# A change to a kernel

A Trainium2 kernel in raw Bass. Each change is traced through the code before it is run; then its result is given, and at the end why.

## The inputs

From the reference program:

~~~python
D_MODEL = 1024
BATCH = 1
SEQ = 512
DEPTH = 2
N_A_LAYERS = DEPTH // 2
N_B_LAYERS = DEPTH - N_A_LAYERS
HEAD_DIM = 64
ROPE_DIMS = HEAD_DIM // 4
ROPE_THETA = 500000.0
NORM_EPS = 1e-5
Q_BLOCK = 128
DIFF_HEADS = 6
DIFF_V_DIM = 2 * HEAD_DIM
DIFF_QK_WIDTH = DIFF_HEADS * 2 * HEAD_DIM
DIFF_V_WIDTH = DIFF_HEADS * DIFF_V_DIM
MEM_TOKENS = 256
MEM_HEADS = 4
MEM_Q_WIDTH = MEM_HEADS * HEAD_DIM
DIL_GROUPS = ((128, 1), (512, 4), (2048, 16))
DIL_HEADS = 12
DIL_BLOCK = 128
DIL_QK_WIDTH = len(DIL_GROUPS) * DIL_HEADS * HEAD_DIM
A_IN_WIDTH = 2 * DIFF_QK_WIDTH + DIFF_V_WIDTH + MEM_Q_WIDTH
B_IN_WIDTH = DIL_QK_WIDTH + MEM_Q_WIDTH
MIX_OUT_WIDTH = DIFF_V_WIDTH + MEM_Q_WIDTH
PEER_HEADS = 8
PEER_N_KEYS = 128
PEER_N_EXPERTS = PEER_N_KEYS ** 2
PEER_TOPK = 16
PEER_QUERY_DIM = 256
PEER_HALF = PEER_QUERY_DIM // 2
PEER_CHUNK = 128
kernel_name = "hybrid_diffattn_dilated_peer_yoco"
_drawn_inputs = setup_inputs
def setup_inputs(seed: int = 0) -> dict:
    key = jax.random.key(seed)
    ks = jax.random.split(key, 18)
    f32 = jnp.float32
    def nrm(k, shape, scale):
        return jax.random.normal(k, shape, f32) * scale
    def gain(k, shape):
        return 1.0 + 0.02 * jax.random.normal(k, shape, f32)
    D = D_MODEL
    return {
        "x": nrm(ks[0], (BATCH, SEQ, D), 1.0),
        "mem": nrm(ks[1], (BATCH, MEM_TOKENS, D), 1.0),
        "norm_mix": gain(ks[2], (DEPTH, D)),
        "a_w_in": nrm(ks[3], (N_A_LAYERS, D, A_IN_WIDTH), D ** -0.5),
        "a_lambda": nrm(ks[4], (N_A_LAYERS, 4, HEAD_DIM), 0.1),
        "a_subln": gain(ks[5], (N_A_LAYERS, DIFF_V_DIM)),
        "b_w_in": nrm(ks[6], (N_B_LAYERS, D, B_IN_WIDTH), D ** -0.5),
        "norm_mem": gain(ks[7], (DEPTH, D)),
        "w_mem_kv": nrm(ks[8], (DEPTH, D, 2 * MEM_Q_WIDTH), D ** -0.5),
        "w_out": nrm(ks[9], (DEPTH, MIX_OUT_WIDTH, D), MIX_OUT_WIDTH ** -0.5),
        "norm_ffn": gain(ks[10], (DEPTH, D)),
        "peer_wq": nrm(ks[11], (DEPTH, D, PEER_HEADS * PEER_QUERY_DIM), D ** -0.5),
        "peer_keys": nrm(ks[12], (DEPTH, PEER_HEADS, 2, PEER_N_KEYS, PEER_HALF), PEER_HALF ** -0.5),
        "peer_u": nrm(ks[13], (DEPTH, PEER_N_EXPERTS, D), D ** -0.5),
        "peer_v": nrm(ks[14], (DEPTH, PEER_N_EXPERTS, D), PEER_TOPK ** -0.5),
        "shared_norm": gain(ks[15], (D,)),
        "shared_w_kv": nrm(ks[16], (D, 2 * DIL_QK_WIDTH), D ** -0.5),
        "final_norm": gain(ks[17], (D,)),
    }
def setup_inputs(seed=0):
    import zlib
    import numpy as np
    out = dict(_drawn_inputs(seed))
    spreads = {}
    factors = {'a_lambda': 3.219,
     'norm_mem': 7.605,
     'shared_norm': 7.251,
     'final_norm': 8.28,
     'a_subln': 2.968,
     'norm_ffn': 2.975}
    for name, (base, spread) in spreads.items():
        noise = np.random.default_rng([zlib.crc32(name.encode()), seed]).standard_normal(out[name].shape)
        drawn = base * np.exp(spread * noise) if base else spread * noise
        out[name] = jnp.asarray(drawn.astype(out[name].dtype))
    for name, factor in factors.items():
        out[name] = (out[name] * factor).astype(out[name].dtype)
    return out
~~~

## The kernel

This version passes the check below. Parts that the changes do not touch are left out, as marked.

~~~python
import math
from contextlib import ExitStack
import numpy as np
import concourse.bass as bass
from concourse import mybir
F32 = mybir.dt.float32
F32R = mybir.dt.float32r
BF16 = mybir.dt.bfloat16
U32 = mybir.dt.uint32
ALU = mybir.AluOpType
ACT = mybir.ActivationFunctionType
AX = mybir.AxisListType
ds = bass.ds
P = 128
D = 1024
S = 512
M = 256
HD = 64
KC = D // P
TT = S // P
MT = M // P
# ... lines 22 to 33 left out
HEADS = 8
# ... lines 35 to 37 left out
HC = 2
CH = 2 * HC
# ... lines 40 to 57 left out
    def sb(self, name, shape, dt=F32):
        return self.ctx.enter_context(self.nc.sbuf_tensor(f"{self.name}_{name}", shape, dt))
# ... lines 60 to 81 left out
def rstd_stage(nc, name, src, width, out):
    n_src = len(src)
    with Stage(nc, name) as st:
        junk = st.sb("junk", [P, width])
        ssq = st.sb("ssq", [P, n_src])
        squared, meaned, rooted, done = [st.sem(s) for s in ("squared", "meaned", "rooted", "done")]
        with nc.Block() as block:
            @block.vector
            def _(dve):
# ... lines 91 to 96 left out
                dve.tensor_scalar(ssq[:, :], ssq[:, :], 1.0 / width, EPS, ALU.mult, ALU.add).then_inc(meaned, 1)
# ... lines 98 to 104 left out
def turn_stage(nc, name, ident, parts, out, gain):
    out_hi, out_lo = out
    n_part = len(parts)
    with Stage(nc, name) as st:
        rowscaled = any(p[1] is not None for p in parts)
        scaled = st.sb("scaled", [P, n_part, KC * P]) if rowscaled else None
        bank = st.ps("bank", [P, 4, 512])
        rows_ready, turned, hi_ready, moved = [st.sem(s) for s in ("rows_ready", "turned", "hi_ready", "moved")]
        def moves(f):
# ... lines 114 to 116 left out
        with nc.Block() as block:
            @block.tensor
            def _(pe):
                for f in range(KC):
# ... lines 121 to 127 left out
                    last.then_inc(turned, 1)
            @block.scalar
            def _(act):
                for f in range(KC):
                    act.wait_ge(turned, f + 1)
                    for hi, _, fr in moves(f):
                        last = act.activation(hi, fr, ACT.Copy, scale=1.0 if gain(f) is None else gain(f))
                    last.then_inc(hi_ready, 1)
            @block.vector
            def _(dve):
# ... lines 138 to 140 left out
                for f in range(KC):
                    dve.wait_ge(hi_ready, f + 1)
                    for hi, lo, fr in moves(f):
                        last = dve.scalar_tensor_tensor(out=lo, in0=fr, scalar=1.0 if gain(f) is None else gain(f),
                                                        in1=hi.bitcast(F32), op0=ALU.mult, op1=ALU.subtract)
                    last.then_inc(moved, 1)
                dve.wait_ge(moved, KC)
def feature_proj_stage(nc, name, w_dram, first, n_tiles, h, cols, out, rope=None):
    turns = n_tiles // 2
    h_hi, h_lo = h
    with Stage(nc, name) as st:
        w = st.sb("w", [P, 2, KC, P])
        w_hi = st.sb("w_hi", [P, 2, KC, P], F32R)
        w_lo = st.sb("w_lo", [P, 2, KC, P], F32R)
        bank = st.ps("bank", [P, 2, 512])
        w_loaded = [st.sem(f"w_loaded{u}") for u in range(2)]
        hi_ready, lo_ready, summed, bank_free = [
            st.sem(s) for s in ("hi_ready", "lo_ready", "summed", "bank_free")]
        if rope:
            cos, sin, swap = rope
# ... lines 161 to 164 left out
        def flat(t, u):
            return t[:, u, :, :].rearrange("p k f -> p (k f)")
        with nc.Block() as block:
            @block.sync
            def _(sp):
                for u in range(2):
                    sp.dma_start(w[:, u, :, :], w_dram[first + u]).then_inc(w_loaded[u], 16)
                if turns > 1:
                    with sp.Fori(1, turns) as i:
                        for u in range(2):
                            sp.wait_ge(lo_ready, i * 2 + (u - 1))
# ... lines 176 to 178 left out
            def _(act):
                with act.Fori(0, turns) as i:
                    for u in range(2):
                        act.wait_ge(w_loaded[u], i * 16 + 16)
                        act.wait_ge(summed, i * 2 + (u + 1))
                        act.activation(flat(w_hi, u), flat(w, u), ACT.Copy).then_inc(hi_ready, 1)
            @block.gpsimd
            def _(pool):
                with pool.Fori(0, turns) as i:
                    for u in range(2):
                        pool.wait_ge(hi_ready, i * 2 + (u + 1))
                        pool.tensor_tensor(flat(w_lo, u), flat(w, u), flat(w_hi, u).bitcast(F32),
                                           ALU.subtract).then_inc(lo_ready, 1)
            @block.tensor
            def _(pe):
                pe.sem_inc(summed, 2)
                def product(i, u):
                    pe.wait_ge(lo_ready, i * 2 + (u + 1))
                    pe.wait_ge(bank_free, i * 2 + (u + 1))
                    for k in range(KC):
                        for s, (a, b) in enumerate(((w_hi, h_hi), (w_lo, h_hi), (w_hi, h_lo))):
# ... lines 200 to 202 left out
                def swap_product(i, u):
                    pe.wait_ge(sin_ready, i * 2 + (u + 1))
                    pe.wait_ge(rot_done, i * 2 + (u + 1))
                    pe.matmul(rbank[:, u, 0:cols], swap[:, :], tsin[:, u, 0:cols],
# ... lines 207 to 223 left out
            def _(dve):
# ... lines 225 to 227 left out
                def halves(i, u):
                    dve.wait_ge(summed, i * 2 + (u + 3))
                    dve.wait_ge(rot_done, i * 2 + (u + 1))
                    dve.tensor_tensor(tsin[:, u, 0:cols], bank[:, u, 0:cols], sin[:, 0:cols],
                                      ALU.mult).then_inc(sin_ready, 1)
                    dve.tensor_tensor(tcos[:, u, 0:cols], bank[:, u, 0:cols], cos[:, 0:cols],
# ... lines 234 to 256 left out
def token_proj_stage(nc, name, w_dram, first, n_chunks, cw, lhs, out, add=False):
# ... lines 258 to 260 left out
    with Stage(nc, name) as st:
        w = st.sb("w", [P, 2, KC, cw])
        w_hi = st.sb("w_hi", [P, 2, KC, cw], F32R)
        w_lo = st.sb("w_lo", [P, 2, KC, cw], F32R)
        bank = st.ps("bank", [P, 4, 512])
        w_loaded = [st.sem(f"w_loaded{u}") for u in range(2)]
        hi_ready, lo_ready, summed, moved = [st.sem(s) for s in ("hi_ready", "lo_ready", "summed", "moved")]
        def piece(t, c, s):
            return t[:, c % 2, s * KS:(s + 1) * KS, :].rearrange("p k f -> p (k f)")
        with nc.Block() as block:
            @block.sync
            def _(sp):
                for c in range(n_chunks):
                    if c >= 2:
                        sp.wait_ge(lo_ready, (c - 1) * NS)
                    sp.dma_start(w[:, c % 2, :, :], w_dram[first + c]).then_inc(w_loaded[c % 2], 16)
            @block.scalar
            def _(act):
                for c in range(n_chunks):
# ... lines 280 to 282 left out
                    for s in range(NS):
                        act.activation(piece(w_hi, c, s), piece(w, c, s), ACT.Copy).then_inc(hi_ready, 1)
            @block.gpsimd
            def _(pool):
                for c in range(n_chunks):
                    for s in range(NS):
                        pool.wait_ge(hi_ready, c * NS + s + 1)
                        pool.tensor_tensor(piece(w_lo, c, s), piece(w, c, s), piece(w_hi, c, s).bitcast(F32),
                                           ALU.subtract).then_inc(lo_ready, 1)
            @block.tensor
            def _(pe):
                for c in range(n_chunks):
                    for t in range(tiles):
                        n = c * tiles + t
                        if n >= 4:
                            pe.wait_ge(moved, n - 3)
                        for k in range(KC):
                            if t == 0 and k % KS == 0:
                                pe.wait_ge(lo_ready, c * NS + k // KS + 1)
                            for s, (a, b) in enumerate(((0, w_hi), (0, w_lo), (1, w_hi))):
                                mm = pe.matmul(bank[:, n % 4, 0:cw], lhs[t](c, k, a), b[:, c % 2, k, :],
                                               start=(k == 0 and s == 0), stop=(k == KC - 1 and s == 2))
                        mm.then_inc(summed, 1)
            @block.vector
            def _(dve):
                for c in range(n_chunks):
                    for t in range(tiles):
                        n = c * tiles + t
                        dve.wait_ge(summed, n + 1)
                        to = out(t, c)
                        if add:
                            dve.tensor_tensor(to, bank[:, n % 4, 0:cw], to, ALU.add).then_inc(moved, 1)
                        else:
                            dve.tensor_copy(to, bank[:, n % 4, 0:cw]).then_inc(moved, 1)
def attention_stage(nc, name, ident, units, width, vw, neg_lam=None):
    diff = neg_lam is not None
    n_units = len(units)
    with Stage(nc, name) as st:
        e = st.sb("e", [P, 2, 2, 512])
        eT = st.sb("eT", [P, 2, 768 if not diff else 512])
        comb = st.sb("comb", [P, 2, 512]) if diff else None
        stat = st.sb("stat", [P, 2, 8])
        s_ps = st.ps("s_ps", [P, 2, 2, 512])
        t_ps = st.ps("t_ps", [P, 2, 512])
        o_ps = st.ps("o_ps", [P, 2, 512])
        scored, maxed, biased, exped, mixed, turned, t_moved, valued, o_moved, own = [
            st.sem(s) for s in ("scored", "maxed", "biased", "exped", "mixed", "turned", "t_moved",
# ... lines 330 to 335 stand in the diff
                def scores(n):
                    if n >= 2:
                        pe.wait_ge(exped, n - 1)
                    for col, q, k, mask in units[n][0]:
                        b, c0, w = col // 512, col % 512, k.shape[-1]
                        to = s_ps[:, n % 2, b, c0:c0 + w]
                        mm = pe.matmul(to, q, k, start=True, stop=mask is None, skip_group_check=True)
                        if mask is not None:
                            m, off, idb = mask
                            mm = pe.matmul(s_ps[:, n % 2, b, c0 + off:c0 + off + m.shape[-1]], idb, m,
                                           start=False, stop=True, skip_group_check=True)
                    mm.then_inc(scored, 1)
# ... lines 348 to 354 stand in the diff
                            e[:, n % 2, b // 4, (b % 4) * P:(b % 4 + 1) * P]
# ... lines 356 to 362 stand in the diff
                    for b, v in enumerate(blocks):
                        mm = pe.matmul(o_ps[:, n % 2, 0:vw], eT[:, n % 2, b * P:(b + 1) * P], v,
                                       start=(b == 0), stop=(b == len(blocks) - 1))
                    mm.then_inc(valued, 1)
                scores(0)
                for n in range(n_units):
                    if n + 1 < n_units:
                        scores(n + 1)
                    if n:
                        outputs(n - 1)
                    values(n)
                outputs(n_units - 1)
            @block.scalar
            def _(act):
                def move_turned(n):
# ... lines 378 to 386 stand in the diff
                        act.wait_ge(mixed if diff else turned, n - 1)
                    w = n_cols(n)
                    if diff:
                        for p in range(2):
                            ins = act.activation(e[:, n % 2, p, 0:w], s_ps[:, n % 2, p, 0:w], ACT.Exp,
                                                 bias=stat[:, n % 2, 2 + p:3 + p], scale=SCALE,
                                                 accum_out=stat[:, n % 2, 4 + p:5 + p])
                    else:
                        ins = act.activation(
                            e[:, n % 2, :, :].rearrange("p a b -> p (a b)")[:, 0:w],
                            s_ps[:, n % 2, :, :].rearrange("p a b -> p (a b)")[:, 0:w], ACT.Exp,
                            bias=stat[:, n % 2, 2:3], scale=SCALE, accum_out=stat[:, n % 2, 4:5])
                    ins.then_inc(exped, 1)
                    if n:
                        move_turned(n - 1)
                move_turned(n_units - 1)
# ... lines 403 to 408 stand in the diff
                                      ALU.mult).then_inc(o_moved, 1)
                for n in range(n_units):
                    w = n_cols(n)
                    dve.wait_ge(scored, n + 1)
                    if diff:
                        dve.tensor_reduce(stat[:, n % 2, 0:2], s_ps[:, n % 2, :, 0:w], AX.X, ALU.max).then_inc(maxed, 1)
                    else:
                        dve.tensor_reduce(stat[:, n % 2, 0:1],
                                          s_ps[:, n % 2, :, :].rearrange("p a b -> p (a b)")[:, 0:w],
                                          AX.X, ALU.max).then_inc(maxed, 1)
                    dve.wait_ge(maxed, n + 1)
                    k = 2 if diff else 1
                    if n >= 2:
# ... lines 422 to 427 stand in the diff
                    dve.wait_ge(exped, n + 1)
                    step(dve.reciprocal(stat[:, n % 2, 6:6 + k], stat[:, n % 2, 4:4 + k]))
                    if diff:
                        step(dve.scalar_tensor_tensor(out=stat[:, n % 2, 7:8], in0=stat[:, n % 2, 4:5],
                                                      scalar=neg_lam, in1=stat[:, n % 2, 7:8],
                                                      op0=ALU.mult, op1=ALU.mult))
                        if n >= 2:
                            dve.wait_ge(turned, n - 1)
# ... lines 436 to 441 stand in the diff
    with Stage(nc, "lam") as st:
        junk = st.sb("junk", [P, HD])
        dots = st.sb("dots", [P, 2])
        dotted, exped, own = st.sem("dotted"), st.sem("exped"), st.sem("own")
        with nc.Block() as block:
            @block.vector
            def _(dve):
                for n in range(2):
                    dve.tensor_tensor_reduce(junk[:, :], lam_rows[:, 2 * n * HD:(2 * n + 1) * HD],
                                             lam_rows[:, (2 * n + 1) * HD:(2 * n + 2) * HD], 1.0, 0.0,
                                             ALU.mult, ALU.add, dots[:, n:n + 1]).then_inc(dotted, 1)
                    dve.wait_ge(dotted, n + 1)
                dve.wait_ge(exped, 1)
                step = Steps(dve, own)
                step(dve.tensor_tensor(neg_lam, dots[:, 1:2], dots[:, 0:1], ALU.subtract))
                step(dve.tensor_scalar(neg_lam, neg_lam, -LAMBDA_INIT, None, ALU.add))
            @block.scalar
            def _(act):
                act.wait_ge(dotted, 2)
                act.activation(dots[:, :], dots[:, :], ACT.Exp).then_inc(exped, 1)
def subln_stage(nc, o, gain, gain_out):
    with Stage(nc, "subln") as st:
        sq = st.sb("sq", [P, TT, DIFF_HEADS * P])
        ss = st.sb("ss", [P, TT * DIFF_HEADS])
        own, meaned, rooted = st.sem("own"), st.sem("meaned"), st.sem("rooted")
        with nc.Block() as block:
            @block.vector
            def _(dve):
                step = Steps(dve, own)
                view = o[:, :, 0:DIFF_HEADS * P]
                step(dve.tensor_tensor(sq[:, :, :], view, view, ALU.mult))
                for t in range(TT):
                    step.mark(dve.tensor_reduce(ss[:, t * DIFF_HEADS:(t + 1) * DIFF_HEADS],
                                                sq[:, t, :].rearrange("p (h c) -> p h c", c=P), AX.X, ALU.add))
                step(dve.tensor_scalar(gain_out, gain, 1.0 - LAMBDA_INIT, None, ALU.mult))
                dve.tensor_scalar(ss[:, :], ss[:, :], 1.0 / P, EPS, ALU.mult, ALU.add).then_inc(meaned, 1)
                dve.wait_ge(rooted, 1)
                step(dve.reciprocal(ss[:, :], ss[:, :]))
                for t in range(TT):
                    for h in range(DIFF_HEADS):
                        n = t * DIFF_HEADS + h
                        step.mark(dve.tensor_scalar(o[:, t, h * P:(h + 1) * P], o[:, t, h * P:(h + 1) * P],
                                                    ss[:, n:n + 1], None, ALU.mult))
                step.wait()
            @block.scalar
            def _(act):
                act.wait_ge(meaned, 1)
                act.activation(ss[:, :], ss[:, :], ACT.Sqrt).then_inc(rooted, 1)
class Hidden:
    def __init__(self, st, x_hi, x_lo, u_dram, h_dram, first):
        self.x_hi, self.x_lo, self.u_dram, self.h_dram, self.first = x_hi, x_lo, u_dram, h_dram, first
        self.raw = st.sb("u_raw", [P, 2, HC, KC, P])
        self.hi = st.sb("u_hi", [P, 2, HC, KC, P], F32R)
        self.lo = st.sb("u_lo", [P, 2, HC, KC, P], F32R)
        self.h_sb = st.sb("h_sb", [P, 2, HC, S])
        self.h_ps = st.ps("h_ps", [P, HC, 512])
        self.loaded = [st.sem(f"u_loaded{u}") for u in range(2)]
# ... lines 499 to 510 stand in the diff
        sp.wait_ge(self.gelued, m * (2 * HC) + HC * (u + 2))
        sp.dma_start(self.h_dram[ds(m + self.first // 2, 1), :, HC * u:HC * (u + 1), :]
                     .rearrange("o i b t -> (o i) b t"), self.h_sb[:, u, :, :]).then_inc(self.stored[u], 16)
    def stored_all(self, sp, chunks):
        for u in range(2):
            sp.wait_ge(self.stored[u], 16 * (chunks // 2 + 1))
    def prime_scalar(self, act):
        act.sem_inc(self.gelued, HC)
        for u in range(2):
            act.sem_inc(self.stored[u], 16)
# ... lines 521 to 527 stand in the diff
        for b in blocks:
# ... lines 529 to 537 stand in the diff
        steps = [(b, k, s) for b in range(HC) for k in range(KC) for s in range(3)]
# ... lines 539 to 547 stand in the diff
            mm = pe.matmul(self.h_ps[:, b, :], w[:, u, b, k, :], mv[:, k, :], start=(k == 0 and s == 0), stop=last)
            if last:
                mm.then_inc(self.hidden, 1)
def route_stage(nc, name, ident, iota16, keysT, qT, routeT, experts):
    HP = 2 * HEADS
    PER = NK // HC // 2 // TT
    HM = PER // 2
    HK = HEADS * TOPK
    with Stage(nc, name) as st:
        q_tile = st.sb("q_tile", [P, HP, P])
        sc = st.sb("sc", [P, HP, NK])
        rest = st.sb("rest", [P, HP, NK])
        best = st.sb("best", [P, HP, TOPK])
        best_at = st.sb("best_at", [P, HP, TOPK], U32)
        best_f = st.sb("best_f", [P, HP, TOPK])
        cand = sc[:, :, :].rearrange("p (h a) n -> p h (a n)", a=2)
        crest = rest[:, :, :].rearrange("p (h a) n -> p h (a n)", a=2)
        top = st.sb("top", [P, HEADS, TOPK])
        top_at = st.sb("top_at", [P, HEADS, TOPK], U32)
        pos = st.sb("pos", [P, 2, HK], U32)
        pos_f = st.sb("pos_f", [P, 2, HK])
        hit = rest[:, :, :].rearrange("p a (b c) -> p (a b) c", c=TOPK)
        pick = st.sb("pick", [P, 2, HK])
        shifted = st.sb("shifted", [P, HEADS, TOPK])
        gate = st.sb("gate", [P, HEADS, TOPK])
        gsum = st.sb("gsum", [P, HEADS])
        idle = st.sb("idle", [P, 1])
        s_ps = st.ps("s_ps", [P, 4, 512])
        t_ps = st.ps("t_ps", [P, 512])
        q_loaded, scored, moved, own, shift_done, exped, routed, turned, done = [
            st.sem(s) for s in ("q_loaded", "scored", "moved", "own", "shift_done", "exped", "routed",
                                "turned", "done")]
        hid = Hidden(st, *experts, 0)
        with nc.Block() as block:
            @block.sync
            def _(sp):
                def load_q(t):
                    sp.dma_start(q_tile[:, :, :], qT[:, :, ds(t * P, P)]).then_inc(q_loaded, 16)
# ... lines 586 to 593 left out
                sp.dma_start(q_tile[:, :, :], qT[:, :, 0:P]).then_inc(q_loaded, 16)
                for u in range(2):
                    sp.dma_start(hid.raw[:, u, :, :, :], hid.u_dram[u]).then_inc(hid.loaded[u], 16)
# ... lines 597 to 606 left out
            def _(pe):
                hid.prime_tensor(pe)
                with pe.Fori(0, TT) as t:
# ... lines 610 to 620 left out
                    pe.transpose(t_ps[:, 0:P], pick[:, 0, :], ident[:, :])
                    pe.transpose(t_ps[:, P:2 * P], pick[:, 1, :], ident[:, :])
                    pe.transpose(t_ps[:, 2 * P:3 * P], gate[:, :, :].rearrange("p h k -> p (h k)"),
                                 ident[:, :]).then_inc(turned, 1)
            @block.scalar
            def _(act):
                hid.prime_scalar(act)
                act.sem_inc(moved, 1)
                def turn(t, last):
                    act.wait_ge(scored, t + 1)
                    act.wait_ge(done, t + 1)
                    for b in range(4):
                        ins = act.activation(sc[:, 4 * b:4 * b + 4, :].rearrange("p h n -> p (h n)"),
                                             s_ps[:, b, :], ACT.Copy)
# ... lines 635 to 647 left out
            def _(dve):
# ... lines 649 to 653 left out
                def top16(n, val, at, src, left):
# ... lines 655 to 657 left out
                    for r in range(n):
                        step.mark(dve.max_index(at[:, r, 0:8], val[:, r, 0:8], src[:, r, :]))
# ... lines 660 to 664 left out
                    for r in range(n):
                        step.mark(dve.max_index(at[:, r, 8:16], val[:, r, 8:16], left[:, r, :]))
                    settled()
                with dve.Fori(0, TT) as t:
# ... lines 669 to 681 left out
                    dve.tensor_tensor(shifted[:, :, :], top[:, :, :],
                                      top[:, :, 0:1].broadcast_to([P, HEADS, TOPK]),
                                      ALU.subtract).then_inc(shift_done, 1)
                    flat = top_at[:, :, :].rearrange("p h k -> p (h k)")
                    step.mark(dve.tensor_scalar(pos[:, 0, :], flat, 4, None, ALU.logical_shift_right))
                    step(dve.tensor_scalar(pos[:, 1, :], flat, TOPK - 1, None, ALU.bitwise_and))
# ... lines 688 to 705 left out
                    dve.wait_ge(turned, t + 1)
                    dve.tensor_scalar(routeT[:, :, ds(t * P, P)],
                                      t_ps[:, 0:3 * P].rearrange("p (a b) -> p a b", b=P), 1.0, None,
                                      ALU.mult).then_inc(done, 1)
def gate_stage(nc, name, iota_row, routeT, g_dram, experts):
    BATCH = 8
    SLOTS = 2 * BATCH
    PARTS = TB // 4 // 2
    with Stage(nc, name) as st:
# ... lines 715 to 721 left out
        bank = st.ps("bank", [P, 4, 512])
# ... lines 723 to 725 left out
        hid = Hidden(st, *experts, NK // HC // 2)
        with nc.Block() as block:
            @block.vector
            def _(dve):
                step = Steps(dve, own)
                step(dve.tensor_copy(gate_hi[:, :], routeT[:, 2, :]))
                step(dve.tensor_tensor(gate_lo[:, :], routeT[:, 2, :], gate_hi[:, :].bitcast(F32), ALU.subtract))
                wide = [P, BATCH, NK]
                iota = iota_row[:, :].unsqueeze(1).broadcast_to(wide)
                with dve.Fori(0, S // SLOTS) as i:
                    for u in range(2):
                        t = i * SLOTS + u * BATCH
                        at = slice(u * BATCH, (u + 1) * BATCH)
# ... lines 739 to 743 left out
                        dve.tensor_tensor(rows[:, at, :], iota, per_token(routeT[:, 0, ds(t, BATCH)]), ALU.is_equal)
                        dve.wait_ge(equal, i * 2 + (u + 1))
                        dve.tensor_tensor(cols_hi[:, at, :], cols_eq[:, u, :, :],
                                          per_token(gate_hi[:, ds(t, BATCH)].bitcast(F32)), ALU.mult)
                        dve.tensor_tensor(cols_lo[:, at, :], cols_eq[:, u, :, :],
# ... lines 749 to 771 left out
            def _(act):
# ... lines 773 to 776 left out
                def move(pair, b, q):
                    act.wait_ge(multiplied, pair * (2 * TB) + (b * TB + 4 * q + 4 + SLOTS))
                    act.activation(gbuf[b][:, :, 4 * q:4 * q + 4].rearrange("p j t -> p t j"),
                                   bank[:, q % 4, :].rearrange("p (t j) -> p t j", j=NK), ACT.Copy).then_inc(moved, 1)
                def block_of_tokens(pair, b, last):
                    act.wait_ge(stored[b], pair * 16 + 16)
                    for u in range(2):
                        if u == 0 or not last:
                            hid.split_hi(act, pair * 2 + (b + u), (u + 1) % 2)
                        for q in range(PARTS):
                            move(pair, b, u * PARTS + q)
                            if q % (PARTS // HC) == PARTS // HC - 1:
                                b_done = q // (PARTS // HC)
# ... lines 790 to 797 left out
            def _(sp):
# ... lines 799 to 806 left out
                for u in range(2):
                    sp.dma_start(hid.raw[:, u, :, :, :], hid.u_dram[hid.first + u]).then_inc(hid.loaded[u], 16)
# ... lines 809 to 816 left out
def expert_stage(nc, name, v_dram, h_dram, g_dram, x):
    HALF = D // 2
    with Stage(nc, name) as st:
        v_raw = st.sb("v_raw", [P, 2, CH, D])
        v_hi = st.sb("v_hi", [P, 2, CH, D], F32R)
        v_lo = st.sb("v_lo", [P, 2, CH, D], F32R)
        w_raw = st.sb("w_raw", [P, 2, CH, S])
        g_sb = st.sb("g_sb", [P, 2, NTB, CH, TB])
        w_hi = st.sb("w_hi", [P, 2, CH, S], F32R)
        w_lo = st.sb("w_lo", [P, 2, CH, S], F32R)
        bank = st.ps("bank", [P, TT, 2, 512])
        v_loaded, h_loaded, g_loaded = [[st.sem(f"{s}_loaded{c}") for c in range(2)] for s in "vhg"]
        v_hi_ready, v_lo_ready, weighted, w_hi_ready, w_lo_ready, valued, added = [
            st.sem(s) for s in ("v_hi_ready", "v_lo_ready", "weighted", "w_hi_ready", "w_lo_ready",
                                "valued", "added")]
        def flat(t, u):
            return t[:, u, :, :].rearrange("p b d -> p (b d)")
        with nc.Block() as block:
            @block.sync
            def _(sp):
                def load(m, u, wait):
                    if wait:
                        sp.wait_ge(w_lo_ready, m * 2 + (u - 1))
                    sp.dma_start(w_raw[:, u, :, :], h_dram[ds(m * 2 + u, 1)]
                                 .rearrange("o i b t -> (o i) b t")).then_inc(h_loaded[u], 16)
                    sp.dma_start(g_sb[:, u, :, :, :], g_dram[:, 0:NTB, ds((m * 2 + u) * CH, CH), :])\
                        .then_inc(g_loaded[u], 16)
                    if wait:
                        sp.wait_ge(v_lo_ready, m * (2 * CH) + (u - 1) * CH)
                    sp.dma_start(v_raw[:, u, :, :], v_dram[ds(m * 2 + u, 1)]
                                 .rearrange("o i b d -> (o i) b d")).then_inc(v_loaded[u], 16)
                for u in range(2):
                    load(0, u, False)
                with sp.Fori(1, NCH // 2) as m:
                    for u in range(2):
                        load(m, u, True)
            @block.scalar
            def _(act):
# ... lines 855 to 865 stand in the diff
                    for u in range(2):
                        for b in range(CH):
                            pool.wait_ge(v_hi_ready, m * (2 * CH) + (u * CH + b + 1))
                            pool.tensor_tensor(v_lo[:, u, b, :], v_raw[:, u, b, :], v_hi[:, u, b, :].bitcast(F32),
                                               ALU.subtract).then_inc(v_lo_ready, 1)
            @block.vector
            def _(dve):
                with dve.Fori(0, NCH // 2) as m:
                    for u in range(2):
                        dve.wait_ge(h_loaded[u], m * 16 + 16)
                        dve.wait_ge(g_loaded[u], m * 16 + 16)
                        h = w_raw[:, u, :, :].rearrange("p b (n t) -> p b n t", t=TB)
                        dve.tensor_tensor(h, h, g_sb[:, u, :, :, :].rearrange("p n b t -> p b n t"),
                                          ALU.mult).then_inc(weighted, 1)
                        dve.wait_ge(w_hi_ready, m * 2 + (u + 1))
                        dve.tensor_tensor(flat(w_lo, u), flat(w_raw, u), flat(w_hi, u).bitcast(F32),
                                          ALU.subtract).then_inc(w_lo_ready, 1)
                dve.wait_ge(valued, NCH + 2)
                for t in range(TT):
                    to = x[:, t, :]
                    dve.tensor_tensor(to, bank[:, t, :, :].rearrange("p a b -> p (a b)"), to,
                                      ALU.add).then_inc(added, 1)
                dve.wait_ge(added, TT)
            @block.tensor
            def _(pe):
                pe.sem_inc(valued, 2)
                def chunk(m, u, first=False, last=False):
                    pe.wait_ge(w_lo_ready, m * 2 + (u + 1))
                    for b in range(CH):
                        pe.wait_ge(v_lo_ready, m * (2 * CH) + (u * CH + b + 1))
                        for t in range(TT):
                            for s, (w, v) in enumerate(((w_hi, v_hi), (w_hi, v_lo), (w_lo, v_hi))):
                                for half in range(2):
                                    mm = pe.matmul(bank[:, t, half, :], w[:, u, b, t * P:(t + 1) * P],
                                                   v[:, u, b, half * HALF:(half + 1) * HALF],
                                                   start=first and b == 0 and s == 0,
                                                   stop=last and b == CH - 1 and s == 2)
                    mm.then_inc(valued, 1)
# ... lines 904 to 927 left out
def trunk(nc, a, out):
    with ExitStack() as ctx:
        def sb(name, shape, dt=F32):
            return ctx.enter_context(nc.sbuf_tensor(name, shape, dt))
# ... lines 932 to 935 left out
        swap = sb("swap", [P, P])
        cos = sb("cos", [P, S])
        sin = sb("sin", [P, S])
# ... lines 939 to 953 left out
        with Stage(nc, "start") as st:
            wide = st.sb("wide", [P, P])
            lam_rows = st.sb("lam_rows", [P, 4 * HD])
            narrow("first", wide, [
                (x[:, :, :], a["x"][0].rearrange("(t p) d -> p t d", p=P)),
                (ident[:, :], a["c_ident"]), (iota_row[:, :], a["c_iota"]),
                (swap[:, :], a["c_swap"]), (cos[:, :], a["c_cos"]), (sin[:, :], a["c_sin"]),
# ... lines 961 to 973 left out
        def memory_attention(layer, o, q_memT):
            with Stage(nc, f"mem{layer}") as st:
# ... lines 976 to 978 left out
                kT = st.sb("kT", [P, MT, M])
# ... lines 980 to 985 left out
                feature_proj_stage(nc, f"m{layer}k", a[f"w_mem_k{layer}"], 0, 2, mem, M, kT)
                token_proj_stage(nc, f"m{layer}v", a[f"w_mem_v{layer}"], 0, 1, M, token_tiles(mem, MT),
                                 lambda t, c: v[:, t, :])
                units = []
                for h in range(MEM_HEADS):
                    r0 = (h % 2) * HD
                    for t in range(TT):
                        units.append((
                            [(0, q_memT[r0:r0 + HD, h // 2, t * P:(t + 1) * P], kT[r0:r0 + HD, h // 2, :], None)],
                            [v[:, b, h * HD:(h + 1) * HD] for b in range(MT)],
                            o[:, t, D - M + h * HD:D - M + (h + 1) * HD]))
                attention_stage(nc, f"m{layer}a", ident, units, M, HD)
        def mix_out(layer, o, gain, strided):
            with Stage(nc, f"out{layer}") as st:
                oT = pair(st, "oT")
                def columns(t):
                    def at(f):
                        if not strided:
                            return None
                        if f < DIL_HEADS * HD // P:
                            return [p[:, f, t::DIL] for p in oT]
                        return [p[:, f, t * P:(t + 1) * P] for p in oT]
                    return at
                turn_stage(nc, f"o{layer}t", ident, [(o[:, t, :], None, columns(t)) for t in range(TT)], oT, gain)
                token_proj_stage(nc, f"o{layer}w", a[f"w_out{layer}"], 0, 2, 512, token_tiles(oT, TT),
                                 lambda t, c: x[:, t, c * 512:(c + 1) * 512], add=True)
        def peer(layer):
            with Stage(nc, f"peer{layer}") as st:
                routeT = st.sb("routeT", [P, 3, S])
                h = pair(st, "x")
                experts = (h[0], h[1], a[f"u{layer}"], h_dram)
                x_to_h(f"f{layer}", G_FFN0 + layer, h)
                with Stage(nc, f"rt{layer}") as st2:
                    qT = st2.sb("qT", [P, 2 * HEADS, S])
                    keysT = st2.sb("keysT", [P, 2 * HEADS, NK])
                    load_stage(nc, f"p{layer}l", [(keysT[:, :, :], a[f"keys{layer}"])])
                    feature_proj_stage(nc, f"p{layer}q", a[f"w_peer_q{layer}"], 0, 2 * HEADS, h, S, qT)
                    route_stage(nc, f"p{layer}r", ident, iota_row[:, 0:TOPK], keysT, qT, routeT, experts)
                gate_stage(nc, f"p{layer}g", iota_row, routeT, g_dram, experts)
            expert_stage(nc, f"p{layer}e", a[f"v{layer}"], h_dram, g_dram, x)
        with Stage(nc, "layer0") as st:
            o = st.sb("o", [P, TT, D])
# ... lines 1028 to 1041 stand in the diff
                units = []
                for h in range(NA):
                    for t in range(TT):
                        n = (t + 1) * P
                        units.append((
                            [(512 * p, qT[p * HD:(p + 1) * HD, h, t * P:(t + 1) * P],
                              kT[p * HD:(p + 1) * HD, h, 0:n], (causal[:, :], t * P, ident_b[:, :]))
                             for p in range(2)],
                            [v[:, b, h * P:(h + 1) * P] for b in range(t + 1)],
                            o[:, t, h * P:(h + 1) * P], n))
                attention_stage(nc, "aa", ident, units, None, P, neg_lam[:, :])
                subln_stage(nc, o, subln[:, 0:1], subln[:, 1:2])
            memory_attention(0, o, q_memT)
            mix_out(0, o, lambda f: subln[:, 1:2] if f < NA else None, False)
        peer(0)
        with Stage(nc, "layer1") as st:
            q_memT = st.sb("q_memT", [P, MT, S])
            NT = 3 * DIL_HEADS * HD // P
            with Stage(nc, "dil") as st2:
                kT = st2.sb("kT", [P, NT, S])
                v = st2.sb("v", [P, TT, NT * P])
                def value_tiles(h):
                    return [lambda c, k, part, t=t: h[part][:, k, t * P:(t + 1) * P] if c < 2
                            else h[part][:, k, t::DIL] for t in range(TT)]
                with Stage(nc, "kv_in") as st3:
                    h = pair(st3, "h")
                    x_to_h("sh", G_SHARED, h)
                    feature_proj_stage(nc, "sk", a["w_shared_k"], 0, NT, h, S, kT, (cos, sin, swap))
                    token_proj_stage(nc, "sv", a["w_shared_v"], 0, 6, 384, value_tiles(h),
                                     lambda t, c: v[:, t, c * 384:(c + 1) * 384])
                qT = st2.sb("qT", [P, NT, S])
                with Stage(nc, "q_in") as st3:
                    h = pair(st3, "h2")
                    x_to_h("b1", G_MIX1, h, again=True)
                    feature_proj_stage(nc, "bq", a["w_b_feat"], 0, NT, h, S, qT, (cos, sin, swap))
                    feature_proj_stage(nc, "bm", a["w_b_feat"], NT, MT, h, S, q_memT)
                o_dil = st2.sb("o_dil", [P, TT, DIL_HEADS * HD])
                masks = st2.sb("masks", [P, DIL, S + 2 * P], BF16)
# ... lines 1080 to 1082 left out
                units = []
                for h in range(DIL_HEADS):
                    for r in range(DIL):
                        segs, blocks = [], []
                        for g in range(3):
                            f, r0 = (g * DIL_HEADS + h) // 2, (h % 2) * HD
                            q = qT[r0:r0 + HD, f, r::DIL]
                            hv = (g * DIL_HEADS + h) * HD
                            if g == 0:
                                segs.append((0, q, kT[r0:r0 + HD, f, :], (masks[:, r, 0:S], 0, ident_b[:, :])))
                                blocks += [v[:, b, hv:hv + HD] for b in range(TT)]
                            else:
                                col = S + (g - 1) * P
                                segs.append((col, q, kT[r0:r0 + HD, f, r::DIL],
                                             (masks[:, r, col:col + P], 0, ident_b[:, :])))
                                blocks.append(v[:, r, hv:hv + HD])
                        units.append((segs, blocks, o_dil[:, r, h * HD:(h + 1) * HD]))
                attention_stage(nc, "ba", ident, units, S + 2 * P, HD)
# ... lines 1101 to 1110 left out
def shape_constants():
# ... lines 1112 to 1115 left out
    cos = np.ones((P, S), f4)
    sin = np.zeros((P, S), f4)
    swap = np.zeros((P, P), f4)
    for h in range(P // HD):
        for d in range(half):
            lo, hi = h * HD + d, h * HD + half + d
            cos[lo] = cos[hi] = np.cos(ang[:, d])
            sin[lo] = sin[hi] = np.sin(ang[:, d])
            swap[lo, hi] = 1.0
            swap[hi, lo] = -1.0
# ... lines 1126 to 1133 left out
    return {
        "c_ident": np.eye(P, dtype=f4),
        "c_iota": np.tile(np.arange(P, dtype=f4)[None, :], (P, 1)), "c_swap": swap, "c_cos": cos, "c_sin": sin,
        "c_causal": causal.astype(f4), "c_masks": masks,
    }
def layouts(inp):
# ... lines 1140 to 1148 left out
    r = {
# ... lines 1150 to 1155 left out
        "w_a_feat": feat(np.concatenate([a_w[:, 0:2 * dq], a_w[:, 3 * dq:]], axis=1)),
# ... lines 1157 to 1159 left out
    for l in range(2):
# ... lines 1161 to 1165 left out
        r[f"u{l}"] = inp["peer_u"][l].reshape(NK, NK // HC, HC, KC, P).transpose(1, 4, 2, 3, 0)
# ... lines 1167 to 1179 left out
~~~

## The check

Each version is built for the chip and then run in the instruction-level simulator with its race detector on. The run must end, and the outputs must be finite and agree with the reference within bounds. A version can fail by a data race, a semaphore race, a deadlock, NaN or inf, wrong values, a read of memory that it has not written, or a refusal by the build. The simulator fills memory that was never written with NaN and refuses most reads of bytes that still belong to an earlier tile.

## Change 1, to the kernel above

~~~diff
--- before.py
+++ after.py
@@ -330,6 +330,13 @@
                                 "valued", "o_moved", "own")]
         def n_cols(n):
             return units[n][3] if diff else width
+        def movers(n):
+            w = len(units[n][1]) * P
+            return 4 * P if split else w, w
+        def turned_cols(lo, hi):
+            return t_ps[:, :, :].rearrange("p a b -> p (a b)")[:, lo:hi]
+        split = not diff and width > 4 * P
+        moves = 2 if split else 1
         with nc.Block() as block:
             @block.tensor
             def _(pe):
@@ -348,7 +355,7 @@
                 def values(n):
                     pe.wait_ge(mixed if diff else exped, n + 1)
                     if n >= 1:
-                        pe.wait_ge(t_moved, n)
+                        pe.wait_ge(t_moved, moves * n)
                     blocks = units[n][1]
                     for b in range(len(blocks)):
                         fr = comb[:, n % 2, b * P:(b + 1) * P] if diff else \
@@ -356,7 +363,7 @@
                         mm = pe.transpose(t_ps[:, b // 4, (b % 4) * P:(b % 4 + 1) * P], fr, ident[:, :])
                     mm.then_inc(turned, 1)
                 def outputs(n):
-                    pe.wait_ge(t_moved, n + 1)
+                    pe.wait_ge(t_moved, moves * (n + 1))
                     if n >= 2:
                         pe.wait_ge(o_moved, n - 1)
                     blocks = units[n][1]
@@ -378,9 +385,8 @@
                     act.wait_ge(turned, n + 1)
                     if n >= 2:
                         act.wait_ge(valued, n - 1)
-                    w = len(units[n][1]) * P
-                    act.activation(eT[:, n % 2, 0:w], t_ps[:, :, :].rearrange("p a b -> p (a b)")[:, 0:w],
-                                   ACT.Copy).then_inc(t_moved, 1)
+                    cut = movers(n)[0]
+                    act.activation(eT[:, n % 2, 0:cut], turned_cols(0, cut), ACT.Copy).then_inc(t_moved, 1)
                 for n in range(n_units):
                     act.wait_ge(biased, n + 1)
                     if n >= 2:
@@ -403,6 +409,12 @@
             @block.vector
             def _(dve):
                 step = Steps(dve, own)
+                def move_turned(n):
+                    dve.wait_ge(turned, n + 1)
+                    if n >= 2:
+                        dve.wait_ge(valued, n - 1)
+                    cut, w = movers(n)
+                    dve.tensor_copy(eT[:, n % 2, cut:w], turned_cols(cut, w)).then_inc(t_moved, 1)
                 def finish(n):
                     dve.wait_ge(valued, n + 1)
                     dve.tensor_scalar(units[n][2], o_ps[:, n % 2, 0:vw], stat[:, n % 2, 6:7], None,
@@ -422,6 +434,8 @@
                         dve.wait_ge(exped, n - 1)
                     dve.tensor_scalar(stat[:, n % 2, 2:2 + k], stat[:, n % 2, 0:k], -SCALE, None,
                                       ALU.mult).then_inc(biased, 1)
+                    if n and split:
+                        move_turned(n - 1)
                     if n >= 2:
                         finish(n - 2)
                         dve.wait_ge(o_moved, n - 1)
@@ -436,6 +450,8 @@
                         dve.scalar_tensor_tensor(out=comb[:, n % 2, 0:w], in0=e[:, n % 2, 1, 0:w],
                                                  scalar=stat[:, n % 2, 7:8], in1=e[:, n % 2, 0, 0:w],
                                                  op0=ALU.mult, op1=ALU.add).then_inc(mixed, 1)
+                if split:
+                    move_turned(n_units - 1)
                 for n in range(max(0, n_units - 2), n_units):
                     finish(n)
 def lambda_stage(nc, lam_rows, neg_lam):
@@ -499,12 +515,11 @@
         self.stored = [st.sem(f"h_stored{u}") for u in range(2)]
         self.hi_ready, self.lo_ready, self.hidden, self.gelued = [
             st.sem(s) for s in ("hi_ready", "lo_ready", "hidden", "gelued")]
-    def flat(self, t, u):
-        return t[:, u, :, :, :].rearrange("p b k i -> p (b k i)")
+    def flat(self, t, u, b):
+        return t[:, u, b, :, :].rearrange("p k i -> p (k i)")
     def load(self, sp, m, u, wait=True):
         if wait:
-            sp.wait_ge(self.hi_ready, m * 2 + (u - 1))
-            sp.wait_ge(self.lo_ready, m * 2 + (u - 1))
+            sp.wait_ge(self.lo_ready, m * (2 * HC) + HC * (u - 1))
         sp.dma_start(self.raw[:, u, :, :, :], self.u_dram[ds(m * 2 + (self.first + u), 1)]
                      .rearrange("o p b k i -> (o p) b k i")).then_inc(self.loaded[u], 16)
     def store(self, sp, m, u):
@@ -521,7 +536,8 @@
     def split_hi(self, act, m, u):
         act.wait_ge(self.loaded[u], m * 16 + 16)
         act.wait_ge(self.hidden, m * (2 * HC) + HC * (u + 1))
-        act.activation(self.flat(self.hi, u), self.flat(self.raw, u), ACT.Copy).then_inc(self.hi_ready, 1)
+        for b in range(HC):
+            act.activation(self.flat(self.hi, u, b), self.flat(self.raw, u, b), ACT.Copy).then_inc(self.hi_ready, 1)
     def gelu(self, act, m, u, blocks=range(HC)):
         if blocks[0] == 0:
             act.wait_ge(self.stored[u], m * 16 + 16)
@@ -529,9 +545,10 @@
             act.wait_ge(self.hidden, m * (2 * HC) + (HC * (u + 2) + b + 1))
             act.activation(self.h_sb[:, u, b, :], self.h_ps[:, b, :], ACT.Gelu).then_inc(self.gelued, 1)
     def split_lo(self, pool, m, u):
-        pool.wait_ge(self.hi_ready, m * 2 + (u + 1))
-        pool.tensor_tensor(self.flat(self.lo, u), self.flat(self.raw, u), self.flat(self.hi, u).bitcast(F32),
-                           ALU.subtract).then_inc(self.lo_ready, 1)
+        for b in range(HC):
+            pool.wait_ge(self.hi_ready, m * (2 * HC) + (HC * u + b + 1))
+            pool.tensor_tensor(self.flat(self.lo, u, b), self.flat(self.raw, u, b),
+                               self.flat(self.hi, u, b).bitcast(F32), ALU.subtract).then_inc(self.lo_ready, 1)
     def prime_tensor(self, pe):
         pe.sem_inc(self.hidden, 2 * HC)
     def product(self, pe, m, u, part, parts):
@@ -539,9 +556,8 @@
         n = len(steps) // parts
         for at in range(part * n, (part + 1) * n):
             b, k, s = steps[at]
-            if at == 0:
-                pe.wait_ge(self.lo_ready, m * 2 + (u + 1))
             if k == 0 and s == 0:
+                pe.wait_ge(self.lo_ready, m * (2 * HC) + (HC * u + b + 1))
                 pe.wait_ge(self.gelued, m * (2 * HC) + (HC * u + b + 1))
             w, mv = ((self.hi, self.x_hi), (self.lo, self.x_hi), (self.hi, self.x_lo))[s]
             last = k == KC - 1 and s == 2
@@ -855,11 +871,11 @@
                 with act.Fori(0, NCH // 2) as m:
                     for u in range(2):
                         act.wait_ge(valued, m * 2 + (u + 1))
+                        act.wait_ge(weighted, m * 2 + (u + 1))
+                        act.activation(flat(w_hi, u), flat(w_raw, u), ACT.Copy).then_inc(w_hi_ready, 1)
                         act.wait_ge(v_loaded[u], m * 16 + 16)
                         for b in range(CH):
                             act.activation(v_hi[:, u, b, :], v_raw[:, u, b, :], ACT.Copy).then_inc(v_hi_ready, 1)
-                        act.wait_ge(weighted, m * 2 + (u + 1))
-                        act.activation(flat(w_hi, u), flat(w_raw, u), ACT.Copy).then_inc(w_hi_ready, 1)
             @block.gpsimd
             def _(pool):
                 with pool.Fori(0, NCH // 2) as m:
@@ -1028,14 +1044,13 @@
             q_memT = st.sb("q_memT", [P, MT, S])
             NA = DIFF_HEADS
             with Stage(nc, "diff") as st2:
-                qT = st2.sb("qT", [P, NA, S])
-                kT = st2.sb("kT", [P, NA, S])
+                qkT = st2.sb("qkT", [P, 2 * NA, S])
+                qT, kT = qkT[:, 0:NA, :], qkT[:, NA:, :]
                 v = st2.sb("v", [P, TT, NA * P])
                 with Stage(nc, "a_in") as st3:
                     h = pair(st3, "h")
                     x_to_h("a0", G_MIX0, h)
-                    feature_proj_stage(nc, "aq", a["w_a_feat"], 0, NA, h, S, qT, (cos, sin, swap))
-                    feature_proj_stage(nc, "ak", a["w_a_feat"], NA, NA, h, S, kT, (cos, sin, swap))
+                    feature_proj_stage(nc, "aqk", a["w_a_feat"], 0, 2 * NA, h, S, qkT, (cos, sin, swap))
                     feature_proj_stage(nc, "am", a["w_a_feat"], 2 * NA, MT, h, S, q_memT)
                     token_proj_stage(nc, "av", a["w_a_tok"], 0, 2, 384, token_tiles(h, TT),
                                      lambda t, c: v[:, t, c * 384:(c + 1) * 384])
~~~

### Trace

1. Hunks, in order.
 - Attention helpers: `movers`, `turned_cols`, `split`, `moves`.
 - `values` and `outputs`: waits on `t_moved` scaled by `moves`.
 - ACT `move_turned`: copies `t_ps` to `eT` only up to `cut`.
 - DVE: new `move_turned`, called in the unit loop after `biased` and once after the loop.
 - `Hidden`: `flat` takes `b`; `hi_ready` and `lo_ready` count blocks; the loader's `hi_ready` wait is removed; `product` waits per block.
 - `expert_stage`: ACT makes `w_hi` before `v_hi`.
 - Layer 0: `qkT` holds q and k, filled by one projection "aqk" of 12 tiles.

2. Helper values. With `neg_lam` given, `not diff` is false and short-circuits, so `width=None` is never compared; `moves` is 1. Memory attention has width 256: `split` false, `cut = w = 256`. For "ba", width is 512 + 256 = 768: `split` true, `moves` 2. Blocks are 4 for g == 0 plus 2, so w = 768 and `cut` = 512. `4 * P if split else w, w` parses as a pair. `split` is assigned before `movers` is called. For the two unsplit calls, the column ranges and counts are the old ones.

3. Do the two movers collide in PSUM? `t_ps` is [P, 2, 512] fp32, 2 KiB per bank. ACT reads columns 0..511, bank 0; DVE reads 512..767, bank 1. The Trainium skill's PSUM page makes the hazard one bank and quadrant shared by two engines at once; these are different banks. PE's transposes of unit n wait `t_moved >= 2n`, so both earlier reads are complete. The destinations `eT[..., 0:512]` and `eT[..., 512:768]` are disjoint and lie in a 768-column tile. DVE takes one fp32 PSUM input and writes fp32 SBUF, which is legal.

4. Can mixed increments meet a `t_moved` wait? Suspicion: ACT runs ahead and supplies two increments while DVE supplies none. ACT's move n waits `turned >= n + 1`, raised by `values(n)`, which first waits `t_moved >= 2n`. Therefore neither mover can increment for n before both have finished n-1. For n = 1 the wait is 2: the only possible increments are ACT(0) and DVE(0). For n = 5 it is 10, again all ten existing increments. `outputs(n)` waits 2n + 2 before `values(n + 1)` is issued, so the same set must meet it. No odd value is awaited. Two engines do increment unordered, but every wait needs both.

5. Does DVE's earlier blocking point close a cycle? DVE trip n waits `scored >= n + 1`, produces `biased`, then waits `turned >= n` for move n-1.
 - n = 1: PE issues scores(0), scores(1), values(0); values(0) needs `exped >= 1`, obtained after DVE's trip 0. DVE proceeds.
 - n = 5: PE needs scores(5) with `exped >= 4`; outputs(3) with `t_moved >= 8` and `o_moved >= 2`; values(4) with `exped >= 5`. DVE move 3 ran in trip 4, finish(1) in trip 3, and ACT's exp 4 needed `biased >= 5`, from trip 4. Nothing awaits DVE beyond its present point. The `valued >= 3` wait is outputs(2), issued earlier still.
 - ACT trip 5 runs exp 5, which waits `turned >= 4`, then move 4; DVE's later `exped >= 6` wait follows its own move.
 - finish(3) then waits `valued >= 4`, that is outputs(3), already supplied by both moves of 3.

6. The tail, with N = 48 units (12 heads, `TT` = 4 strided residues). DVE leaves trip 47 with move 46 and finish(45) done. outputs(46) waits 94 and `o_moved >= 45`, met by finish(0..44). values(47) also waits 94. Then DVE's final move 47 waits `turned >= 48` and `valued >= 46`; outputs(47) waits 96 and `o_moved >= 46`. finish(46) and finish(47) follow. No cycle is left.

7. Slot reuse in `eT`: DVE's write for n waits `valued >= n - 1`, raised by outputs(n-2), the last reader of slot n%2. At n = 2 that is outputs(0). Both writes precede outputs(n) by the doubled wait. On DVE the new copy touches neither `stat` nor `own`, so the neighbouring counts stay: `biased` before it, finish(n-2) and its `o_moved` wait after it. The write-after-read concern closes on `valued`.

8. Hidden block counts, HC = 2. One u-turn adds 2 to each semaphore, one m adds 4. Block (m, u, b) is `4m + 2u + b + 1`: (0,0,0) is 1, (0,1,1) is 4, (1,0,0) is 5. `split_lo` and `product` use exactly that. `load` for (1,0) waits 4 - 2 = 2, the end of split (0,0); for (1,1) it waits 4; for (3,0) it waits 10, the end of (2,0). `flat` covers k and i of a single block, 1024 elements, for raw, hi and lo alike.

9. The removed loader wait on `hi_ready`: is ACT's read of `raw` still ordered before the overwriting DMA? Each Pool subtraction waits the same block's `hi_ready`, which ACT raises on completion, then raises `lo_ready`. The loader waits for both blocks' `lo_ready`, so ACT's read is covered through Pool.

10. Overwrites of `hi` and `lo`. `split_hi` waits `hidden >= 4m + 2(u + 1)` with 4 primed: for (1,0), 6 means two real increments, the completed product (0,0). Pool's reads of the old hi precede that, since each block's product waited for its `lo_ready`. The pieces of lo follow hi. In `product`, 48 steps split at 24 per block; the wait sits at `k == 0 and s == 0`, so b = 1's weights are awaited before its first matmul. For any split into parts, the start of each block is still visited. Some callers in the route and gate stages are left out; any direct semaphore wait there cannot be checked. The printed gate call only passes through `split_hi`.

11. Expert order. ACT at (m, u) now waits `weighted` before `v_loaded`. Does `weighted` need v_hi of the same turn? DVE waits only `h_loaded` and `g_loaded`. SP issues h and g before v in `load`; for load(1,0) it waits `w_lo_ready >= 1`, then `v_lo_ready >= 0 + 4`, both from turn (0,0). Load(1,1)'s h comes after load(1,0)'s v, whose wait is on v_lo (0,0), made by Pool from v_hi (0,0), which is earlier on ACT's queue. A middle turn (3,0) waits w_lo of 5 and v_lo of 20, all of (2,0). No cycle. DVE's `w_lo` waits `w_hi_ready`, now earlier; PE still waits both lo semaphores, and v_lo implies v_hi. Reuse of w_hi and v_hi remains behind the `valued` wait, which stays first.

12. `qkT`: 12 tiles in one tensor occupy the same bytes as two of 6. The layout's `a_w[:, 0:2 * dq]` puts q in tiles 0..5 and k in 6..11, and `kT = qkT[:, NA:, :]` starts at 6. The projection makes 6 turns, with an even tile count, as it already does with NT = 18. "am" still starts at tile 12. `qT[p * HD:(p + 1) * HD, h, ...]` now slices a view, an access pattern that keeps partition from dim 0. The projection's output lines are left out; they receive a tensor of the same rank as before. Bytes read by attention are written under `qkT` by "aqk".

13. Weighing. No printed line yields a fault. The riskiest new access is DVE's read of `t_ps` bank 1 and its shared count on `t_moved`; `pe.wait_ge(t_moved, moves * n)` together with the `turned` waits closes both. Remaining doubt lies in left-out callers of `Hidden` and in the two-engine semaphore. The forecast is a pass.

Verdict before the run: it passes the check (chance of passing: 86 in 100).

### Result

The version passed the check.

## Why change 1 passed

A near version failed with a data race:

~~~text
PsumBankConflict: PSUM bank conflict (core 0): Activation READ(m0a_t_ps) and the earlier DVE READ(m0a_t_ps) both use PSUM bank 4, partitions 0-31, and nothing orders them: the earlier instruction is DVE instruction #278 and engine Activation is only synchronized with DVE instructions through #277.
Prior Instruction I-2663 : DVE TensorCopy wait:S[m0a_turned]>=1 out=[dt.float32@m0a_eT_set+128:[[1536, 128], [1, 128]]] in=[dt.float32@m0a_t_ps_set+128:[[1024, 128], [1, 128]]]  update:S[m0a_t_moved]++1
[cut]
~~~

From that version to this one:

~~~diff
--- before.py
+++ after.py
@@ -333,9 +333,9 @@
         def movers(n):
             w = len(units[n][1]) * P
-            cut = w if diff else 4 * P if w > 4 * P else P
-            return cut, w
+            return 4 * P if split else w, w
         def turned_cols(lo, hi):
             return t_ps[:, :, :].rearrange("p a b -> p (a b)")[:, lo:hi]
-        moves = 1 if diff else 2
+        split = not diff and width > 4 * P
+        moves = 2 if split else 1
         with nc.Block() as block:
             @block.tensor
@@ -435,5 +435,5 @@
                     dve.tensor_scalar(stat[:, n % 2, 2:2 + k], stat[:, n % 2, 0:k], -SCALE, None,
                                       ALU.mult).then_inc(biased, 1)
-                    if n and not diff:
+                    if n and split:
                         move_turned(n - 1)
                     if n >= 2:
@@ -451,5 +451,5 @@
                                                  scalar=stat[:, n % 2, 7:8], in1=e[:, n % 2, 0, 0:w],
                                                  op0=ALU.mult, op1=ALU.add).then_inc(mixed, 1)
-                if not diff:
+                if split:
                     move_turned(n_units - 1)
                 for n in range(max(0, n_units - 2), n_units):
~~~

The likeliest break was the added second reader of `t_ps`: ACT and DVE drain one transposed unit with nothing ordering them against each other. The code keeps them in different banks. `return 4 * P if split else w, w` cuts at column 512, where a 2 KiB fp32 bank ends, and `split = not diff and width > 4 * P` is true only for width 768. There ACT reads columns 0..511 and DVE 512..767. Memory attention has width 256, so ACT alone moves it.

The near version, outside the diff call, cut at `P` when w was not above `4 * P`. Its message shows this in `m0a`: DVE instruction #278 reads `t_ps` from element 128, 128 columns wide, in bank 4, while Activation reads the same bank and is synchronized only through #277. Columns 0..127 and 128..255 are disjoint but share that bank. `if n and split:` and the later `if split:` remove the DVE move there, and `moves` becomes 1 to match.

The deciding rule is in the PSUM skill page and the message: two engines may not use one bank and quadrant at once, reads against reads included. On the wide call, `values` and `outputs` wait for both moves, so PE never overwrites early.

On a chip. No chip run of this version is shown, and a pass in the simulator leaves that open.

The trace in hindsight. The forecast was right. Step 3 decided it, with step 2: "ACT reads columns 0..511, bank 0; DVE reads 512..767, bank 1", and `cut = w = 256` for memory attention. Recounting the waits gives the trace's values: 8, 10, 94 and 96 for `t_moved`, 2, 4 and 10 for the Hidden loader, 5 and 20 for the expert loader. No step's conclusion is false, but two details are wrong or loose. Step 5 says `exped >= 1` is obtained after DVE's trip 0; it comes during that trip, after its `biased`, since trip 0 itself waits `dve.wait_ge(exped, n + 1)`. Step 6 speaks of `TT`, but the unit loop is `range(DIL)`; DIL's value is not printed, and 4 follows from 512 / DIL matching the mask width `P`. Steps 10 and 12 rested partly on left-out callers and the projection's output lines. The pass settles, for the simulator, those doubts and the two-engine count on `t_moved`.

To carry over. When a PSUM drain is split by columns between ACT and DVE and nothing orders the two against each other, check for every call's width that the cut falls on a 2 KiB bank boundary, or that one engine does the whole move; disjoint columns of one bank are not enough, even for two reads.
